# A change to a kernel

A Trainium2 kernel in raw Bass. Each change is traced through the code before it is run; then its result is given, and at the end why.

## The inputs

From the reference program:

~~~python
D_MODEL = 1024
BATCH = 1
SEQ = 256
DEPTH = 1
N_META = 16
NORM_EPS = 1e-6
DA_HEADS = 8
DA_HEAD_DIM = 64
DA_V_DIM = 2 * DA_HEAD_DIM
DA_QK = DA_HEADS * 2 * DA_HEAD_DIM
DA_V = DA_HEADS * DA_V_DIM
Q_BLOCK = 128
ALIBI_SLOPES = tuple(2.0 ** (-8.0 * (h + 1) / DA_HEADS) for h in range(DA_HEADS))
DN_HEADS = 8
DN_HEAD_DIM = 128
DN_QK = DN_HEADS * DN_HEAD_DIM
DN_V = DN_HEADS * DN_HEAD_DIM
DN_CONV = 4
DN_CHUNK = 64
N_GROUPS = 4
EXPERTS_PER_GROUP = 8
N_EXPERTS = N_GROUPS * EXPERTS_PER_GROUP
D_EXPERT = 256
TOP_K = 2
IN_SIZES = (DA_QK, DA_QK, DA_V, DN_QK, DN_QK, DN_V, DN_V, DN_HEADS, DN_HEADS, D_MODEL, D_MODEL)
IN_OFFSETS = tuple(int(s) for s in np.cumsum(IN_SIZES)[:-1])
W_IN_COLS = int(sum(IN_SIZES))
kernel_name = "hybrid_diffattn_gdn_hmoe_block"
F32 = jnp.float32
~~~

The reference program's inputs, by name, type and shape:

~~~text
x: float32 [1, 256, 1024]
meta_tokens: float32 [16, 1024]
norm1_w: float32 [1, 1024]
w_in: float32 [1, 1024, 9232]
lambda_q1: float32 [1, 64]
lambda_k1: float32 [1, 64]
lambda_q2: float32 [1, 64]
lambda_k2: float32 [1, 64]
da_subln_w: float32 [1, 128]
dn_conv_w: float32 [1, 4, 3072]
dn_A_log: float32 [1, 8]
dn_dt_bias: float32 [1, 8]
dn_norm_w: float32 [1, 128]
w_branch_attn: float32 [1, 1024, 1024]
w_branch_dn: float32 [1, 1024, 1024]
w_out: float32 [1, 1024, 1024]
norm2_w: float32 [1, 1024]
router_group_w: float32 [1, 1024, 4]
router_group_b: float32 [1, 4]
router_expert_w: float32 [1, 1024, 32]
router_expert_b: float32 [1, 32]
expert_w_gate: float32 [1, 32, 1024, 256]
expert_w_up: float32 [1, 32, 1024, 256]
expert_w_down: float32 [1, 32, 256, 1024]
final_norm_w: float32 [1024]
~~~

## The kernel

This version passes the check below. Parts that the changes do not touch are left out, as marked.

~~~python
from contextlib import ExitStack
import math
import concourse.bass as bass
from concourse import mybir
P = 128
D = 1024
NC = D // P
Q = P // 2
META = 16
SEQ = 256
L = META + SEQ
TT = SEQ // P
H = 8
# ... lines 14 to 21 left out
CAP = P // EPB
# ... lines 23 to 25 left out
NSS = 3 * H
# ... lines 27 to 40 left out
TSLOTS = 6
N_UNITS = len(TILES) // 2
V_NORM1, V_SUBLN, V_DNW, V_NORM2, V_CONV = 0, 8, 9, 10, 18
N_VEC = V_CONV + CONV * 3 * H
def hybrid_block(nc, x, meta_tokens, norm1_w, w_in, lambda_q1, lambda_k1, lambda_q2, lambda_k2, da_subln_w,
# ... lines 46 to 48 left out
    with ExitStack() as ctx:
        def sem(name):
            return ctx.enter_context(nc.semaphore(name))
# ... lines 52 to 54 left out
        bank = [ctx.enter_context(nc.psum_tensor(f"bank{i}", [P, 512], F32)) for i in range(8)]
        top = [0]
        def at(start, *shape):
# ... lines 58 to 67 left out
        def new(*shape):
            start = top[0]
            top[0] += math.prod(shape)
            assert top[0] <= FLOATS, top[0]
            return at(start, *shape)
# ... lines 73 to 77 left out
        S = at(spare + 4 * SEQ, H, P)
        ident, ones, tri, strict, causal_add = (new(P) for _ in range(5))
        block16 = new(P)
        ident_c, block16_c, off32_c, off64_c = (new(Q) for _ in range(4))
        tri16, causal_add16, spread16 = (new(P) for _ in range(3))
        own_head = new(H)
# ... lines 84 to 88 left out
        c_eps, c_one = (const[:, i:i + 1] for i in range(2))
        vec = new(P)
        lam_in, lam = new(4, 64), new(8)
        ssq, rstd = new(4), new(4)
# ... lines 93 to 99 stand in the diff
        uT_start = top[0]
        new(2 * NC, L)
        uT_hi, uT_lo = rounded("uT_hi", uT_start, NC, L), rounded("uT_lo", uT_start + NC * L, NC, L)
        dqk_start = top[0]
        dqT, dkT = new(H, L), new(H, L)
        dv_start = top[0]
        dv_tok, dvT_meta, dkT_meta = new(TT, H, P), new(H, META), new(H, META)
# ... lines 107 to 112 left out
        NPREP = 3
        dist, bias = new(TT, L), new(NPREP, L)
# ... lines 115 to 120 left out
        NACC = 3
# ... lines 122 to 130 left out
        NB = 8
        work = [[new(4, P) for _ in range(NB)] for _ in range(2)]
# ... lines 133 to 138 left out
        um = at(zone + 8 * 512, H, P)
# ... lines 140 to 169 left out
        x_in, vec_in, wba_in, small_in = sem("x_in"), sem("vec_in"), sem("wba_in"), sem("small_in")
        h_in, norms_in, stored = sem("h_in"), sem("norms_in"), sem("stored")
        slot_in = [sem(f"slot_in{i}") for i in range(SLOTS)]
        twin_in = {i: sem(f"twin_in{i}") for i in TWINS}
        ident_ready, const_ready = sem("ident_ready"), sem("const_ready")
        vec_T, vec_ready = sem("vec_T"), sem("vec_ready")
        ssq_ready, var_ready, rstd_ready, xn_ready = sem("ssq_ready"), sem("var_ready"), sem("rstd_ready"), sem("xn_ready")
        xT_ready, uT_ready = sem("xT_ready"), sem("uT_ready")
        ba_ready, ba_meta_ready, ba_spread, ba_logits = sem("ba_ready"), sem("ba_meta_ready"), sem("ba_spread"), sem("ba_logits")
        g_exp, g_ready, gc_ready, gc_copied, gate_cols = sem("g_exp"), sem("g_ready"), sem("gc_ready"), sem("gc_copied"), sem("gate_cols")
        cols_dve, lam_dot, lam_exp = sem("cols_dve"), sem("lam_dot"), sem("lam_exp")
        tile_ready, tile_copied, mixed = sem("tile_ready"), sem("tile_copied"), sem("mixed")
        tr_ready, tr_copied = sem("tr_ready"), sem("tr_copied")
        bias_ready, scores_ready, biased, nmax_ready, exp_ready, w_ready = (sem("bias_ready"), sem("scores_ready"), sem("biased"), sem("nmax_ready"), sem("exp_ready"), sem("w_ready"))
        o_ready, osq_ready, oss_ready = sem("o_ready"), sem("osq_ready"), sem("oss_ready")
        conv_ready, csig, silu_ready, csq_ready, css_ready, rs_ready, qk_ready, spread_ready, o_copied = (sem("conv_ready"), sem("csig"), sem("silu_ready"), sem("csq_ready"), sem("css_ready"), sem("rs_ready"), sem("qk_ready"), sem("spread_ready"), sem("o_copied"))
        gate_ready = sem("gate_ready")
        w_hi_ready, w_lo_ready, u_hi, u_lo = sem("w_hi_ready"), sem("w_lo_ready"), sem("u_hi"), sem("u_lo")
        yd_hi_ready, yd_lo_ready = sem("yd_hi_ready"), sem("yd_lo_ready")
        dn_pe = [sem("dn_pe_a"), sem("dn_pe_b")]
# ... lines 190 to 196 stand in the diff
        lgT_ps, lgT_ready, f_u2T_ps, f_u2T = sem("lgT_ps"), sem("lgT_ready"), sem("f_u2T_ps"), sem("f_u2T")
        logits_ready, r_exp_in, r_exp, assigned, ranked, routed = (sem("logits_ready"), sem("r_exp_in"), sem("r_exp"), sem("assigned"), sem("ranked"), sem("routed"))
        rank_ready, comb_ready, ovf_ready, ov_sum, ov_flag = sem("rank_ready"), sem("comb_ready"), sem("ovf_ready"), sem("ov_sum"), sem("ov_flag")
        picked, gathered, xg_a, xg_d, g_sig, hid_ready, hidT_ps, hidT_ready, down_a, down_d, combined = (
            sem(n) for n in ("picked", "gathered", "xg_a", "xg_d", "g_sig", "hid_ready", "hidT_ps", "hidT_ready",
                             "down_a", "down_d", "combined"))
        gate_used, up_used, down_used, pick_made, hid_step, f_step = sem("gate_used"), sem("up_used"), sem("down_used"), sem("pick_made"), sem("hid_step"), sem("f_step")
        f_in, f_h, f_sig, f_hT, f_y, f_acc, f_sum = (sem(n) for n in ("f_in", "f_h", "f_sig", "f_hT", "f_y", "f_acc", "f_sum"))
        ssq3_ready, var3_ready, rstd3_ready, out_ready = sem("ssq3_ready"), sem("var3_ready"), sem("rstd3_ready"), sem("out_ready")
# ... lines 206 to 218 left out
        def split_source(eng, q):
            n = SPLIT[q]
            u, half = divmod(n, 2)
# ... lines 222 to 248 left out
        def wait_tile_out(eng, n):
            kind = TILES[n][0]
            same = [i for i in range(n + 1) if (TILES[i][0] in BY_DVE) == (kind in BY_DVE)]
            eng.wait_ge(mixed if kind in BY_DVE else tile_copied, len(same))
# ... lines 253 to 262 left out
        def merge_rows(a, width):
            return a.unsqueeze(2).broadcast_to([P, a.shape[1], width])
        TR = []
        for h in range(H):
            TR.append(("v", h))
        for m in range(SLOTS_A):
            if 2 <= m < ATT_UNITS + 2:
                TR.append(("w", m - 2))
# ... lines 271 to 311 stand in the diff
        AFTER = 4
# ... lines 313 to 330 stand in the diff
            if what[0] == "half":
                n, half = what[1]
                if half == 0:
                    BEHIND.append(("split", n))
                else:
                    held.append(("tile", n))
            elif what[0] == "spread":
                BEHIND.append(what)
            else:
                BEHIND.append(what)
# ... lines 341 to 348 left out
        def _(sp):
# ... lines 350 to 452 left out
        def _(pool):
            n_step = [0]
            def link(ins):
                n_step[0] += 1
                ins.then_inc(pool_step, 1)
                pool.wait_ge(pool_step, n_step[0])
# ... lines 459 to 482 left out
            for q in range(2):
                rows, cols = slice(q * Q, (q + 1) * Q), slice(q * Q, (q + 1) * Q)
# ... lines 485 to 487 left out
                for b in range(2):
                    half = slice(q * Q + 32 * b, q * Q + 32 * b + 32)
# ... lines 490 to 514 left out
            def att_prep(i):
# ... lines 516 to 520 left out
                    pool.wait_ge(biased, i - NPREP + 1)
                nk = META + (t + 1) * P
                pool.tensor_scalar(bias[:, b, 0:nk], dist[:, t, 0:nk], 2.0 ** (-(h + 1)) / SCALE, 0.0,
                                   ALU.mult, ALU.add).then_inc(bias_ready, 1)
# ... lines 525 to 547 stand in the diff
            pool.wait_ge(rank_ready, 1)
            pool.tensor_scalar(eq, rank, float(CAP), None, ALU.is_ge).then_inc(routed, 1)
            pool.wait_ge(routed, 1)
# ... lines 551 to 553 left out
        def _(pe):
            pe.wait_ge(ident_ready, 1)
            for t in range(3):
                rows = P if t < TT else META
# ... lines 558 to 562 left out
                if t == 0:
                    pe.wait_ge(vec_in, 16 * 5)
                    pe.transpose(bank[0][:, 0:N_VEC], vec_rows[0:N_VEC, :], ident[0:N_VEC, 0:N_VEC]).then_inc(vec_T, 1)
            def ba_logit_products():
                pe.wait_ge(wba_in, 16)
                for t in range(3):
                    rows, c0 = (P, META + t * P) if t < TT else (META, 0)
# ... lines 570 to 573 left out
            def tile(n, chunks=range(NC)):
                kind, j = TILES[n]
                u, half = divmod(n, 2)
# ... lines 577 to 586 left out
                ps = bank[n % 2]
# ... lines 588 to 703 left out
            for m in range(SLOTS_A):
# ... lines 705 to 719 left out
                for i in spread_at(m):
                    spread(SPREAD.index(i))
            def dn(t, c, s):
# ... lines 723 to 730 stand in the diff
                    pe.wait_ge(gate_cols, 2)
                def each(o, lhsT, rhs, start=True, stop=True):
                    for h in range(n):
                        last = pe.matmul(o[:, h, :], lhsT(h), rhs(h), start=start, stop=stop)
                    return last
                if t == "meta":
                    kT = lambda h: dkT_meta.rearrange("p h i -> p (h i)")
                    vT = lambda h: dvT_meta.rearrange("p h i -> p (h i)")
                    col = lambda h: g[:, 2 * H:2 * H + 1]
                    lower = tri16
                else:
                    cols = slice(META + t * P, META + (t + 1) * P)
                    kT = lambda h: dkT[:, 4 * c + h, cols]
                    qT = lambda h: dqT[:, 4 * c + h, cols]
                    col = lambda h: g[:, t * H + 4 * c + h:t * H + 4 * c + h + 1]
                    lower = tri
                buf = lambda i: (lambda h: w[i][:, h, :])
                Xs, Ys, Zs = (bank[2 + 3 * c + i][:, 0:4 * Q].rearrange("p (h i) -> p h i", h=4) for i in range(3))
                def both(o, lhsT, rhs, quarters=(0, 1)):
                    for h in range(n):
                        for q in quarters:
                            rows = slice(q * Q, (q + 1) * Q)
                            last = pe.matmul(o[rows, h, :], lhsT[rows, h, :], rhs[rows, h, :], start=True, stop=True,
                                             tile_position=(q * Q, q * Q))
# ... lines 755 to 819 stand in the diff
                if what == "tile":
                    tile(arg)
                elif what == "half":
                    tile(arg[0], range(arg[1] * NC // 2, (arg[1] + 1) * NC // 2))
# ... lines 824 to 833 stand in the diff
            def piece_turn(i):
                pe.wait_ge(mixed, 16 + 2 * (i + 1))
                if i >= 2:
                    pe.wait_ge(hT_ready, i - 1)
                for k in range(2):
                    for t in range(TT):
                        last = pe.transpose(bank[4 + i % 2][:, (2 * k + t) * P:(2 * k + t + 1) * P],
                                            h_tok[:, t, (2 * i + k) * P:(2 * i + k + 1) * P], ident)
# ... lines 842 to 876 left out
            def wait_weights(pair, odd, s):
                before = 16 * (N_UNITS // TSLOTS) if s < TSLOTS else 0
# ... lines 879 to 969 left out
        def _(act):
# ... lines 971 to 977 left out
            def link(ins):
                n_step[0] += 1
                ins.then_inc(act_step, 1)
                act.wait_ge(act_step, n_step[0])
# ... lines 982 to 1004 left out
            def tile_out(n):
# ... lines 1006 to 1009 left out
                ps = bank[n % 2]
# ... lines 1011 to 1030 left out
                else:
# ... lines 1032 to 1034 left out
                    if kind == "gate":
                        act.activation(gx[:, k % 2, :], ps[:, 0:SEQ], ACT.Copy, scale=0.5)
                    last = act.activation(gs[:, k % 2, :], ps[:, 0:SEQ], ACT.Tanh, scale=0.5)
                last.then_inc(tile_copied, 1)
            def tr_out(key):
                act.wait_ge(tr_ready, TR_NO[key] + 1)
                kind, i = key
                ps = bank[4][:, :].rearrange("p (k e) -> p k e", e=P)
                if kind == "v":
# ... lines 1044 to 1050 stand in the diff
                        act.wait_ge(o_ready, i - 1)
                    act.activation(wT[0:META, i % 2, 0, :], ps[0:META, 0, :], ACT.Copy)
                    last = act.activation(wT[:, i % 2, 1:2 + t, :], ps[:, 1:2 + t, :], ACT.Copy)
                last.then_inc(tr_copied, 1)
# ... lines 1055 to 1057 left out
            for t in range(3):
                act.wait_ge(uT_ready, t + 1)
                act.activation(uT_hi[:, :, TOKENS[t]], uT[:, :, TOKENS[t]], ACT.Copy).then_inc(u_hi, 1)
            for n in range(FIRST["dq"]):
# ... lines 1062 to 1066 left out
                if n == 2:
                    act.wait_ge(lam_dot, 1)
                    act.activation(lam[:, 2:4], lam[:, 0:2], ACT.Exp).then_inc(lam_exp, 1)
# ... lines 1070 to 1073 left out
            def att_exp(i):
# ... lines 1075 to 1077 left out
                for m in range(2):
                    last = act.activation(prob[:, i % 2, m, 0:nk], prob[:, i % 2, m, 0:nk], ACT.Exp, scale=SCALE,
                                          bias=nmax[:, i % 2, m:m + 1], accum_out=rsum[:, i % 2, m:m + 1])
# ... lines 1081 to 1103 left out
            for m in range(SLOTS_A):
# ... lines 1105 to 1118 left out
                if m < ATT_UNITS:
                    att_exp(m)
                if 4 <= m < ATT_UNITS + 4 and m % 2 == 0:
                    att_sq((m - 4) // 2)
# ... lines 1123 to 1168 stand in the diff
                    for q in splits_at(arg):
                        split_high(q)
                elif what == "tile":
                    tile_out(arg)
# ... lines 1173 to 1179 stand in the diff
                else:
                    dn(*arg)
            for n in range(FIRST["yd"], len(TILES)):
                for q in splits_at(n):
                    split_high(q)
            act.dma_start(norm2_pc, norm2_w[0].rearrange("(p c) -> p c", c=NC)).then_inc(norms_in, 16)
            act.dma_start(fnorm_b, final_norm_w.unsqueeze(0).broadcast_to([P, D])).then_inc(norms_in, 16)
# ... lines 1187 to 1190 left out
            def root(into, ready, src, k):
                link(act.activation(into[:, k:k + 1], src[:, k:k + 1], ACT.Ln))
                act.activation(into[:, k:k + 1], into[:, k:k + 1], ACT.Exp, scale=-0.5).then_inc(ready, 1)
# ... lines 1194 to 1251 left out
        def _(dve):
            n_step = [0]
            def link(ins):
                n_step[0] += 1
                ins.then_inc(dve_step, 1)
                dve.wait_ge(dve_step, n_step[0])
            def mark(ins):
                n_step[0] += 1
                ins.then_inc(dve_step, 1)
            def follow():
                dve.wait_ge(dve_step, n_step[0])
# ... lines 1263 to 1281 left out
            for t in range(3):
                dve.wait_ge(xT_ready, t + 1)
                rows = P if t < TT else META
                for k in range(2):
                    ps = bank[2 + 2 * t + k][:, :].rearrange("p (c i) -> p c i", i=P)[:, :, 0:rows]
# ... lines 1287 to 1309 left out
            def logits_of_meta():
# ... lines 1311 to 1314 left out
                stt(tmp17, alog, -1.0, alog, ALU.mult, ALU.max).then_inc(ba_logits, 1)
# ... lines 1316 to 1318 left out
            def decays():
                dve.wait_ge(g_exp, 1)
                link(ts(beta, beta, 1.0, None, ALU.add))
                link(dve.reciprocal(beta, beta))
                ts(nbeta, beta, -1.0, None, ALU.mult)
                link(stt(sp, alog, 0.0, sp, ALU.max, ALU.add))
                stt(g, sp, -1.0, eA, ALU.mult, ALU.mult).then_inc(g_ready, 1)
            def decay_sums():
                dve.wait_ge(gc_ready, 1)
                dve.tensor_copy(gc2.rearrange("p a b -> p (a b)"), bank[5][:, 0:2 * NCOL]).then_inc(gc_copied, 1)
                dve.wait_ge(gc_copied, 1)
                ts(ngc, gc2[:, 0, :], -1.0, None, ALU.mult)
# ... lines 1331 to 1337 stand in the diff
            for n in range(FIRST["dq"]):
                split_lows(n)
                if n == 1:
                    lambda_dots()
# ... lines 1342 to 1351 left out
            def conv(c):
                wait_tile_out(dve, FIRST["dq"] + c)
                a, x_ = acc[:, c % NACC, :], cbuf[:, c % 2, :]
# ... lines 1355 to 1367 left out
            def scale_by(i):
                k = SPREAD.index(i)
                dve.wait_ge(spread_ready, k + 1)
                ps = spread_bank(k)
# ... lines 1372 to 1403 left out
            def tile_out(n):
                kind, j = TILES[n]
                ps = bank[n % 2][:, 0:SEQ]
# ... lines 1407 to 1422 left out
                else:
                    if j == 0:
                        dve.wait_ge(h_in, 16 * TT)
                    piece = h_tok[:, j % 2, (j // 2) * 256:(j // 2 + 1) * 256]
# ... lines 1427 to 1431 left out
            for m in range(SLOTS_A):
# ... lines 1433 to 1444 left out
                for i in spread_at(m):
                    scale_by(i)
                if m >= 24:
                    tile_out(FIRST["dq"] + m)
# ... lines 1449 to 1531 stand in the diff
                    split_lows(arg)
                elif what == "tile":
                    tile_out(arg)
# ... lines 1535 to 1541 stand in the diff
                    last.then_inc(yd_lo_ready, 1)
                else:
                    dn(*arg)
            def piece_out(i):
                dve.wait_ge(hT_ps, i + 1)
                tt(u2T[:, 2 * i:2 * i + 2, :], bank[4 + i % 2][:, :].rearrange("p (c i) -> p c i", c=2),
                   vec[:, V_NORM2 + 2 * i:V_NORM2 + 2 * i + 2].unsqueeze(2).broadcast_to([P, 2, SEQ]), ALU.mult).then_inc(hT_ready, 1)
# ... lines 1549 to 1569 left out
            def first(into, equal, n):
                keep, count = (keep4, pen_cum) if n == 4 else (keep32, cum)
                flat = lambda a: a.rearrange("p t k -> p (t k)")
# ... lines 1573 to 1679 left out
def kernel(**inputs):
# ... lines 1681 to 1686 left out
    for name in _INS:
        a = _np.ascontiguousarray(inputs[name])
        arrays[f"in_{name}_dram"] = a
        args.append(nc.dram_tensor(f"in_{name}_dram", a.shape, _mybir.dt.from_np(a.dtype), kind="ExternalInput").ap())
    for i, (shape, dtype) in enumerate(_OUTS):
        dt = _mybir.dt.from_np(_np.dtype(dtype))
        args.append(nc.dram_tensor(f"out_{i}_dram", shape, dt, kind="ExternalOutput").ap())
# ... lines 1694 to 1697 left out
~~~

## The check

Each version is built for the chip and then run in the instruction-level simulator with its race detector on. The run must end, and the outputs must be finite and agree with the reference within bounds. A version can fail by a data race, a semaphore race, a deadlock, NaN or inf, wrong values, a read of memory that it has not written, or a refusal by the build. The simulator fills memory that was never written with NaN and refuses most reads of bytes that still belong to an earlier tile.

## Change 1, to the kernel above

~~~diff
--- before.py
+++ after.py
@@ -93,7 +93,7 @@
         NCOL = 2 * H + 1
         blog, alog, dtb, eA, beta, g, sp, tmp17 = (new(NCOL) for _ in range(8))
         gc2 = new(2, NCOL)
-        egc, begc, kdec, egt, ngc, nbeta = (new(NCOL) for _ in range(6))
+        egc, nbegc, kdec, egt, ngc, nbeta = (new(NCOL) for _ in range(6))
         ba_meta = new(16)
         mx, rsum, rinv, nmax = (new(2, 2) for _ in range(4))
         top[0] = -(-top[0] // 8) * 8
@@ -190,7 +190,6 @@
         dn_dve = [sem("dn_dve_a"), sem("dn_dve_b")]
         dn_act = [sem("dn_act_a"), sem("dn_act_b")]
         dn_pool = [sem("dn_pool_a"), sem("dn_pool_b")]
-        dec_masked = [sem("dec_masked_a"), sem("dec_masked_b")]
         dve_step, act_step, pool_step = sem("dve_step"), sem("act_step"), sem("pool_step")
         ssq2_ready, var2_ready, rstd2_ready, u2_ready, hT_ps, hT_ready = (
             sem(n) for n in ("ssq2_ready", "var2_ready", "rstd2_ready", "u2_ready", "hT_ps", "hT_ready"))
@@ -271,41 +270,38 @@
             if m >= 16 + 2 and m - 2 < 24:
                 TR.append(("dv", m - 2 - 16))
         TR_NO = {k: i for i, k in enumerate(TR)}
-        STEPS = ["s0", "s1", "s2", "s3", "s4", "s5", "s6", "s7", "x1", "t1", "x2", "t2", "x3", "t3", "w", "v", "o", "q"]
+        STEPS = ["s0", "s1", "s2", "s3", "s4", "s5", "s6", "s7", "t1", "x2", "t2", "x3", "t3", "v", "o", "q"]
         META_STEPS = ["s0", "s1", "s2", "s3", "s4", "s5", "s6", "s7", "w", "m"]
-        DN = [("meta", 0, s) for s in META_STEPS]
-        for t in range(TT):
-            for s in STEPS:
-                DN += [(t, 0, s), (t, 1, s)]
-        WORKS = {
-            "pe": set(STEPS + META_STEPS),
-            "dve": {"s0", "s1", "s2", "s3", "s4", "s5", "s6", "s7", "t1", "t2", "x3", "t3", "q", "m"},
-            "act": {"s0", "s2", "s3", "s4", "s5", "s7", "x1", "x2", "w", "v", "o", "q", "m"},
-            "pool": {"s1", "s7", "t1", "q"},
+        GROUPS = [[("meta", 0, s)] for s in META_STEPS]
+        for s in STEPS[:-1]:
+            GROUPS.append([(0, 0, s), (0, 1, s)])
+        GROUPS += [[(1, 0, "s0"), (1, 1, "s0")], [(0, 0, "q"), (0, 1, "q")]]
+        for s in STEPS[1:]:
+            GROUPS.append([(1, 0, s), (1, 1, s)])
+        DN = [k for group in GROUPS for k in group]
+        SIGNALS = {
+            "dve": {"s0": ("masked", "a0"), "s1": ("a",), "s2": ("a16",), "s3": ("a2", "p"), "s4": ("a4",), "s5": ("a8",), "s6": ("t16",),
+                    "s7": ("kd", "bv"), "t1": ("t32",), "x2": ("r",), "t2": ("t64",), "x3": ("x3",), "t3": ("t128",), "w": ("um",),
+                    "m": ("m",), "o": ("state",), "q": ("normed",)},
+            "act": {"s0": ("decay", "grow"), "s2": ("at",), "s3": ("a2",), "s4": ("a4",), "s5": ("a8",), "s7": ("x1", "tt"),
+                    "x2": ("x2",), "v": ("v",), "m": ("m",), "o": ("sq", "kept"), "q": ("root",)},
+            "pool": {"s2": ("q_scaled",), "s5": ("off",), "q": ("gated",)},
         }
+        NOT_META, NOT_CHUNK, NOT_LAST = ("p", "grow", "x1", "q_scaled", "off"), ("bv",), ("kd", "state")
+        def signals(engine, t, step):
+            if engine == "pe":
+                return [step]
+            skip = NOT_META if t == "meta" else NOT_CHUNK + (NOT_LAST if t == TT - 1 else ())
+            return [name for name in SIGNALS[engine].get(step, ()) if name not in skip]
+        def count_of(engine, t, c, name):
+            made = [(chunk, name_) for chunk, chain, step in DN if chain == c for name_ in signals(engine, chunk, step)]
+            return made.index((t, name)) + 1
+        def wait_dn(eng, engine, t, c, name):
+            eng.wait_ge({"pe": dn_pe, "dve": dn_dve, "act": dn_act, "pool": dn_pool}[engine][c], count_of(engine, t, c, name))
         def small(c, i, half):
             return work[c][i].rearrange("p h (a e) -> p a (h e)", a=1)[:, 0, half * 4 * Q:(half + 1) * 4 * Q].rearrange("p (h e) -> p h e", e=Q)
         def diagonal(a, q):
             return a[q * Q:(q + 1) * Q, :, q * Q:(q + 1) * Q]
-        def works(engine, key):
-            t, _, s = key
-            if t == "meta":
-                if engine == "pool":
-                    return False
-                if engine in ("dve", "act") and s == "w":
-                    return engine == "dve"
-            if engine == "dve" and s == "o":
-                return t == 0
-            return s in WORKS[engine]
-        def done(engine, key, before=False):
-            chain = [k for k in DN if k[1] == key[1]]
-            upto = chain.index(key) + (0 if before else 1)
-            return sum(works(engine, k) for k in chain[:upto])
-        def wait_step(eng, engine, key, before=False):
-            sems = {"pe": dn_pe, "dve": dn_dve, "act": dn_act, "pool": dn_pool}[engine]
-            n = done(engine, key, before)
-            if n:
-                eng.wait_ge(sems[key[1]], n)
         every, first_half, rest = slice(None), slice(0, H // 2), slice(H // 2, H)
         RESULTS = [[(every, every, slice(0, SEQ - P)), (every, first_half, slice(SEQ - P, SEQ))],
                    [(every, rest, slice(SEQ - P, SEQ))]]
@@ -313,18 +309,16 @@
         filler = list(range(FIRST["dq"] + SLOTS_A, FIRST["yd"] - AFTER))
         after = list(range(FIRST["yd"] - AFTER, FIRST["yd"]))
         MIX_ORDER = []
-        groups = [[k] for k in DN if k[0] == "meta"]
-        pairs = [k for k in DN if k[0] != "meta"]
-        groups += [pairs[i:i + 2] for i in range(0, len(pairs), 2)]
-        given = 0
-        for i, group in enumerate(groups):
-            while given < 2 * len(filler) and given * (len(groups) - 4) < i * 2 * len(filler):
-                MIX_ORDER.append(("half", (filler[given // 2], given % 2)))
-                given += 1
+        BEHIND_GROUP = {"s0": 3, "t2": 2}
+        halves = [("half", (n, half)) for n in filler for half in range(2)]
+        for i, group in enumerate(GROUPS):
             MIX_ORDER += [("dn", k) for k in group]
             if i < H:
                 MIX_ORDER.append(("spread", N_DN + i))
-        MIX_ORDER += [("half", (filler[k // 2], k % 2)) for k in range(given, 2 * len(filler))]
+            count = BEHIND_GROUP.get(group[0][2], 1) - (1 if group[0] == ("meta", 0, "s0") else 0)
+            MIX_ORDER += halves[:count]
+            del halves[:count]
+        MIX_ORDER += halves
         BEHIND = []
         held = []
         for what in MIX_ORDER:
@@ -525,23 +519,25 @@
             for i in range(ATT_UNITS):
                 att_prep(i)
             def dn(t, c, s):
-                if not works("pool", (t, c, s)):
+                w = work[c]
+                hs = slice(4 * c, 4 * c + 4)
+                if t == "meta":
                     return
-                w = work[c]
-                n = 1 if t == "meta" else 4
-                hs = slice(4 * c, 4 * c + 4)
-                for engine in ("pe", "act", "dve"):
-                    wait_step(pool, engine, (t, c, s))
-                if s == "s1":
+                if s == "s2":
+                    wait_dn(pool, "pe", t, c, "s2")
+                    wait_dn(pool, "act", t, c, "grow")
                     q = dqT[:, hs, META + t * P:META + (t + 1) * P]
-                    last = pool.tensor_tensor(q, q, w[7][:, 0:n, :], ALU.mult)
-                elif s in ("s7", "t1"):
-                    mask = {"s7": off32_c, "t1": off64_c}[s]
-                    last = pool.tensor_tensor(small(c, 4, 0), small(c, 6, 1), mask.unsqueeze(1).broadcast_to([P, n, Q]), ALU.mult)
+                    pool.tensor_tensor(q, q, w[7], ALU.mult).then_inc(dn_pool[c], 1)
+                elif s == "s5":
+                    wait_dn(pool, "pe", t, c, "s5")
+                    wait_dn(pool, "act", t, c, "at")
+                    pool.tensor_tensor(small(c, 4, 0), small(c, 6, 1), off32_c.unsqueeze(1).broadcast_to([P, 4, Q]), ALU.mult)
+                    pool.tensor_tensor(small(c, 4, 1), small(c, 6, 1), off64_c.unsqueeze(1).broadcast_to([P, 4, Q]),
+                                       ALU.mult).then_inc(dn_pool[c], 1)
                 elif s == "q":
+                    wait_dn(pool, "dve", t, c, "normed")
                     y = gateT[:, hs, t * P:(t + 1) * P]
-                    last = pool.tensor_tensor(y, y, w[7][:, 0:n, :], ALU.mult)
-                last.then_inc(dn_pool[c], 1)
+                    pool.tensor_tensor(y, y, w[5], ALU.mult).then_inc(dn_pool[c], 1)
             for what, arg in BEHIND:
                 if what == "dn":
                     dn(*arg)
@@ -723,8 +719,7 @@
                 w = work[c]
                 X, Y, Z = (bank[2 + 3 * c + i][:, :].rearrange("p (h i) -> p h i", h=4) for i in range(3))
                 n = 1 if t == "meta" else 4
-                for engine in ("act", "dve", "pool"):
-                    wait_step(pe, engine, (t, c, s), before=True)
+                need = lambda engine, *names: [wait_dn(pe, engine, t, c, name) for name in names]
                 if (t, c, s) == DN[0]:
                     pe.wait_ge(tr_copied, len(TR))
                     pe.wait_ge(qk_ready, N_DN)
@@ -755,65 +750,105 @@
                     return last
                 T, TT_, X_ = small(c, 6, 0), small(c, 5, 1), small(c, 5, 0)
                 if s == "s0":
+                    if t == 1:
+                        wait_dn(pe, "dve", 0, c, "state")
+                        wait_dn(pe, "act", 0, c, "kept")
+                    elif t == 0:
+                        wait_dn(pe, "dve", "meta", 0, "m")
+                        wait_dn(pe, "act", "meta", 0, "m")
+                        if c == 1:
+                            pe.wait_ge(qk_ready, NSS)
                     each(X, lambda h: col(h).broadcast_to([P, P]), lambda h: lower)
                     last = each(Y, kT, kT)
                 elif s == "s1":
+                    need("dve", "a0")
+                    if t == 1:
+                        wait_dn(pe, "act", 0, c, "root")
                     for h in range(n):
-                        last = pe.transpose(X[:, h, :], w[1][:, h, :], ident)
+                        for q in range(2):
+                            rows = slice(q * Q, (q + 1) * Q)
+                            last = pe.matmul(Zs[rows, h, :], w[1][rows, h, rows], ident_c[rows, :], start=True, stop=True,
+                                             tile_position=(q * Q, q * Q))
+                elif s == "s2":
+                    need("dve", "a")
+                    last = both(Ys, small(c, 2, 0), ident_c.unsqueeze(1).broadcast_to([P, 4, Q]))
                     if t != "meta":
-                        last = each(Z, kT, qT)
-                elif s == "s2":
-                    for h in range(n):
-                        last = pe.transpose(Y[:, h, :], w[2][:, h, :], ident)
+                        need("act", "grow")
+                        last = each(X, kT, qT)
                 elif s == "s3":
-                    both(Xs, small(c, 4, 0), small(c, 4, 1))
-                    last = both(Zs, small(c, 4, 1), small(c, 4, 0))
+                    need("dve", "a16")
+                    both(Zs, small(c, 4, 0), small(c, 4, 1))
+                    last = both(Ys, small(c, 4, 1), small(c, 4, 0))
                 elif s == "s4":
+                    need("act", "a2")
+                    need("dve", "a2")
+                    both(Zs, small(c, 5, 0), small(c, 5, 1))
                     both(Ys, small(c, 5, 0), T)
-                    both(Xs, small(c, 5, 1), small(c, 5, 0))
-                    last = both(Zs, small(c, 5, 0), small(c, 5, 1))
+                    if t != "meta":
+                        need("dve", "p")
+                    last = both(Xs, small(c, 5, 1), small(c, 5, 0))
                 elif s == "s5":
+                    need("act", "a4")
+                    need("dve", "a4")
                     both(Ys, small(c, 4, 0), T)
                     last = both(Xs, small(c, 4, 1), small(c, 4, 0))
                 elif s == "s6":
+                    need("act", "a8")
+                    need("dve", "a8")
                     last = both(Zs, small(c, 5, 0), T)
                 elif s == "s7":
-                    both(Xs, T, ident_c.unsqueeze(1).broadcast_to([P, 4, Q]))
-                    for h in range(n):
-                        last = pe.transpose(Y[:, h, :], kT(h), ident)
-                    if t == "meta":
-                        last = pe.transpose(Z[:, 0, :], vT(0), ident)
-                elif s in ("x1", "x2"):
-                    last = both(Zs, small(c, 4, 0), T)
-                elif s in ("t1", "t2"):
-                    both(Xs, X_, TT_)
-                    last = both(Zs, TT_, X_, (0, 1) if s == "t1" else (0,))
+                    need("dve", "t16")
+                    last = both(Xs, T, ident_c.unsqueeze(1).broadcast_to([P, 4, Q]))
+                    if t != "meta":
+                        need("pool", "off")
+                        last = both(Zs, small(c, 4, 0), T)
+                    else:
+                        pe.transpose(Z[:, 0, :], vT(0), ident)
+                    if t != TT - 1:
+                        for h in range(n):
+                            last = pe.transpose(Y[:, h, :], kT(h), ident)
+                elif s == "t1":
+                    need("act", "x1", "tt")
+                    both(Zs, TT_, X_)
+                    last = both(Xs, X_, TT_)
+                elif s == "x2":
+                    need("dve", "t32")
+                    both(Zs, small(c, 4, 1), T)
+                    last = each(Y, kT, lambda h: S[:, 4 * c + h, :])
+                elif s == "t2":
+                    need("act", "x2")
+                    both(Zs, TT_, X_, (0,))
+                    last = both(Xs, X_, TT_)
                 elif s == "x3":
+                    need("dve", "t64")
                     for h in range(n):
                         last = pe.matmul(Zs[Q:P, h, :], w[1][0:Q, h, Q:P], T[0:Q, h, :], start=True, stop=True, tile_position=(0, Q))
                 elif s == "t3":
+                    need("dve", "x3")
                     for h in range(n):
                         last = pe.matmul(Xs[0:Q, h, :], X_[Q:P, h, :], w[0][Q:P, h, Q:P], start=True, stop=True, tile_position=(Q, 0))
                 elif s == "w":
-                    if t == "meta":
-                        last = pe.matmul(Z[:, 0, :], w[0][:, 0, :], w[3][:, 0, :], start=True, stop=True)
-                    else:
-                        last = each(X, buf(2), buf(0))
+                    need("act", "tt")
+                    need("dve", "bv")
+                    last = pe.matmul(Z[:, 0, :], w[0][:, 0, :], w[2][:, 0, :], start=True, stop=True)
                 elif s == "m":
+                    need("dve", "um")
                     for half in range(2):
                         last = pe.matmul(bank[2 + half][:, :], w[7][:, 0, :], um[:, 4 * half:4 * half + 4, :],
                                          start=True, stop=True)
                 elif s == "v":
-                    for h in range(n):
-                        pe.matmul(Z[:, h, :], w[0][:, h, :], w[4][:, h, :], start=True, stop=False)
-                        last = pe.matmul(Z[:, h, :], w[6][:, h, :], S[:, 4 * c + h, :], start=False, stop=True)
+                    need("dve", "t128")
+                    last = each(Z, buf(0), buf(2))
                 elif s == "o":
+                    need("act", "v")
+                    need("pool", "q_scaled")
                     for h in range(n):
                         pe.matmul(Y[:, h, :], S[:, 4 * c + h, :], qT(h), start=True, stop=False)
                         last = pe.matmul(Y[:, h, :], w[5][:, h, :], w[3][:, h, :], start=False, stop=True)
                     if t < TT - 1:
                         last = each(X, buf(7), buf(5))
                 elif s == "q":
+                    need("act", "sq")
                     last = pe.matmul(Z, ones, w[6], start=True, stop=True)
                 last.then_inc(dn_pe[c], 1)
             for what, arg in MIX_ORDER:
@@ -824,10 +859,6 @@
                 elif what == "spread":
                     spread(arg)
                 else:
-                    if arg == (0, 1, "s0"):
-                        pe.wait_ge(qk_ready, NSS)
-                        wait_step(pe, "dve", ("meta", 0, "m"))
-                        wait_step(pe, "act", ("meta", 0, "m"))
                     dn(*arg)
             for n in range(FIRST["yd"], FIRST["out"]):
                 tile(n)
@@ -1044,7 +1075,11 @@
                     act.activation(v_meta[0:META, i, :], ps[0:META, 0, :], ACT.Copy)
                     last = act.activation(v_tok[:, :, i, :], ps[:, 1:3, :], ACT.Copy)
                 elif kind == "dv":
-                    last = act.activation(dv_tok[:, :, i, :], ps[:, 1:3, :], ACT.Copy)
+                    if i == 0:
+                        act.wait_ge(g_ready, 1)
+                    for t in range(TT):
+                        k = t * H + i
+                        last = act.activation(dv_tok[:, t, i, :], ps[:, 1 + t, :], ACT.Copy, scale=beta[:, k:k + 1])
                 else:
                     h, t = divmod(i, TT)
                     if i >= 2:
@@ -1123,46 +1158,58 @@
                 if m == 20:
                     roots()
             def dn(t, c, s):
-                if not works("act", (t, c, s)):
-                    return
                 w = work[c]
                 X, Y, Z = (bank[2 + 3 * c + i][:, :].rearrange("p (h i) -> p h i", h=4) for i in range(3))
+                Xs, Ys, Zs = (bank[2 + 3 * c + i][:, 0:4 * Q].rearrange("p (h i) -> p h i", h=4) for i in range(3))
                 n = 1 if t == "meta" else 4
-                Xs, Zs = (bank[2 + 3 * c + i][:, 0:4 * Q].rearrange("p (h i) -> p h i", h=4) for i in (0, 2))
-                if s == "q" and c == 0:
-                    act.preload_act_table_set("natural_log_exp_and_others")
-                wait_step(act, "pe", (t, c, s))
+                done = lambda ins: ins.then_inc(dn_act[c], 1)
                 if s == "s0":
-                    act.wait_ge(dec_masked[c], {"meta": 1, 0: 2 - c, 1: 3 - c}[t])
-                    if t != "meta":
-                        act.activation(w[7][:, 0:n, :], X[:, 0:n, :], ACT.Exp)
+                    wait_dn(act, "dve", t, c, "masked")
                     for h in range(n):
                         k = 2 * H if t == "meta" else t * H + 4 * c + h
                         last = act.activation(w[0][:, h, :], w[0][:, h, :], ACT.Exp, bias=ngc[:, k:k + 1])
+                    done(last)
+                    if t != "meta":
+                        done(act.activation(w[7], X, ACT.Exp))
                 elif s == "s2":
-                    for q in range(2):
-                        last = act.activation(small(c, 6, 1)[q * Q:(q + 1) * Q, 0:n, :], diagonal(Y, q)[:, 0:n, :], ACT.Copy)
-                elif s in ("s3", "s4", "s5"):
-                    last = act.activation(small(c, 4 if s == "s4" else 5, 0)[:, 0:n, :], Xs[:, 0:n, :], ACT.Copy)
-                elif s == "s7" and t == "meta":
-                    for q in range(2):
-                        last = act.activation(diagonal(w[0], q)[:, 0:n, :], Xs[q * Q:(q + 1) * Q, 0:n, :], ACT.Copy)
+                    wait_dn(act, "pe", t, c, s)
+                    done(act.activation(small(c, 6, 1)[:, 0:n, :], Ys[:, 0:n, :], ACT.Copy))
+                elif s == "s3":
+                    wait_dn(act, "pe", t, c, s)
+                    if t == 1:
+                        wait_dn(act, "pool", 0, c, "gated")
+                    done(act.activation(small(c, 5, 0)[:, 0:n, :], Zs[:, 0:n, :], ACT.Copy))
+                elif s in ("s4", "s5"):
+                    wait_dn(act, "pe", t, c, s)
+                    done(act.activation(small(c, 4 if s == "s4" else 5, 0)[:, 0:n, :], Xs[:, 0:n, :], ACT.Copy))
                 elif s == "s7":
-                    last = act.activation(small(c, 5, 1)[:, 0:n, :], Xs[:, 0:n, :], ACT.Copy)
-                elif s in ("x1", "x2"):
-                    last = act.activation(small(c, 5, 0)[:, 0:n, :], Zs[:, 0:n, :], ACT.Copy)
-                elif s == "w" and t != "meta":
-                    last = act.activation(w[6][:, 0:n, :], X[:, 0:n, :], ACT.Copy, scale=-1.0)
+                    wait_dn(act, "pe", t, c, s)
+                    if t == "meta":
+                        for q in range(2):
+                            last = act.activation(diagonal(w[0], q)[:, 0:n, :], Xs[q * Q:(q + 1) * Q, 0:n, :], ACT.Copy)
+                        done(last)
+                    else:
+                        done(act.activation(small(c, 5, 0), Zs, ACT.Copy))
+                        done(act.activation(small(c, 5, 1), Xs, ACT.Copy))
+                elif s == "x2":
+                    wait_dn(act, "pe", t, c, s)
+                    done(act.activation(small(c, 5, 0), Zs, ACT.Copy))
                 elif s == "v":
-                    last = act.activation(w[5][:, 0:n, :], Z[:, 0:n, :], ACT.Copy)
+                    wait_dn(act, "pe", t, c, s)
+                    done(act.activation(w[5], Z, ACT.Copy))
                 elif s == "m":
-                    last = act.activation(S[:, 0:4, :], X, ACT.Copy)
+                    wait_dn(act, "pe", t, c, s)
+                    done(act.activation(S[:, 0:4, :], X, ACT.Copy))
                 elif s == "o":
-                    last = act.activation(w[6][:, 0:n, :], Y[:, 0:n, :], ACT.Square)
+                    wait_dn(act, "pe", t, c, s)
+                    done(act.activation(w[6], Y, ACT.Square))
+                    done(act.activation(w[3], Y, ACT.Copy))
                 elif s == "q":
-                    link(act.activation(w[7][:, 0:n, :], Z[:, 0:n, :], ACT.Ln, scale=1.0 / P, bias=c_eps))
-                    last = act.activation(w[7][:, 0:n, :], w[7][:, 0:n, :], ACT.Exp, scale=-0.5)
-                last.then_inc(dn_act[c], 1)
+                    if c == 0:
+                        act.preload_act_table_set("natural_log_exp_and_others")
+                    wait_dn(act, "pe", t, c, s)
+                    link(act.activation(w[5], Z, ACT.Ln, scale=1.0 / P, bias=c_eps))
+                    done(act.activation(w[5], w[5], ACT.Exp, scale=-0.5))
             act.wait_ge(qk_ready, N_DN)
             for what, arg in BEHIND:
                 if what == "split":
@@ -1173,7 +1220,7 @@
                 elif what == "spread":
                     pass
                 elif what == "result":
-                    wait_step(act, "pool", (TT - 1, arg, "q"))
+                    wait_dn(act, "pool", TT - 1, arg, "gated")
                     for part in RESULTS[arg]:
                         last = act.activation(yd_hi[part], gateT[part], ACT.Copy)
                     last.then_inc(yd_hi_ready, 1)
@@ -1331,7 +1378,7 @@
                 tt(kdec, gc2[:, 1, :], gc2[:, 0, :], ALU.subtract).then_inc(gc_copied, 1)
             def decay_products():
                 dve.wait_ge(gate_cols, 1)
-                tt(begc, beta, egc, ALU.mult).then_inc(gate_cols, 1)
+                tt(nbegc, nbeta, egc, ALU.mult).then_inc(gate_cols, 1)
             def split_lows(n):
                 for q in splits_at(n):
                     split_low(q)
@@ -1449,83 +1496,100 @@
                 if m >= 22:
                     split_lows(FIRST["dq"] + m)
             def dn(t, c, s):
-                if not works("dve", (t, c, s)):
-                    return
                 w = work[c]
-                X, Y, Z = (bank[2 + 3 * c + i][:, :].rearrange("p (h i) -> p h i", h=4)[:, 0:1 if t == "meta" else 4, :] for i in range(3))
                 n = 1 if t == "meta" else 4
+                X, Y, Z = (bank[2 + 3 * c + i][:, :].rearrange("p (h i) -> p h i", h=4)[:, 0:n, :] for i in range(3))
+                Xs, Ys, Zs = (bank[2 + 3 * c + i][:, 0:4 * Q].rearrange("p (h i) -> p h i", h=4)[:, 0:n, :] for i in range(3))
                 k0 = 2 * H if t == "meta" else t * H + 4 * c
                 hs = slice(4 * c, 4 * c + 4)
-                per_head = lambda v: v[:, k0:k0 + n].unsqueeze(2).broadcast_to([P, n, P])
-                if s == "s2":
-                    wait_step(dve, "dve", (t, c, "s1"))
-                else:
-                    wait_step(dve, "pe", (t, c, s))
+                per_head = lambda v, width: v[:, k0:k0 + n].unsqueeze(2).broadcast_to([P, n, width])
+                each_head = lambda m: m.unsqueeze(1).broadcast_to([P, n, m.shape[1]])
                 b = lambda i: w[i][:, 0:n, :]
-                each_head = lambda m: m.unsqueeze(1).broadcast_to([P, n, P])
-                Xs, Ys, Zs = (bank[2 + 3 * c + i][:, 0:4 * Q].rearrange("p (h i) -> p h i", h=4)[:, 0:n, :] for i in range(3))
-                T = small(c, 6, 0)[:, 0:n, :]
+                piece = lambda i, half: small(c, i, half)[:, 0:n, :]
+                T = piece(6, 0)
+                done = lambda ins: ins.then_inc(dn_dve[c], 1)
+                of_pe = lambda: wait_dn(dve, "pe", t, c, s)
                 if s == "s0":
-                    mask = causal_add16 if t == "meta" else causal_add
-                    tt(b(0), X, mask.unsqueeze(1).broadcast_to([P, n, P]), ALU.add).then_inc(dec_masked[c], 1)
-                    wait_step(dve, "act", (t, c, s))
-                    link(tt(b(1), Y, b(0), ALU.mult))
-                    last = tt(b(1), b(1), each_head(strict), ALU.mult)
+                    of_pe()
+                    done(tt(b(0), X, each_head(causal_add16 if t == "meta" else causal_add), ALU.add))
+                    mark(tt(b(1), Y, each_head(strict), ALU.mult))
+                    wait_dn(dve, "act", t, c, "decay")
+                    follow()
+                    done(tt(b(1), b(1), b(0), ALU.mult))
                 elif s == "s1":
-                    last = tt(b(2), X, per_head(nbeta), ALU.mult)
+                    of_pe()
+                    done(tt(piece(2, 0), Zs, per_head(nbeta, Q), ALU.mult))
+                elif s == "s2":
+                    wait_dn(dve, "dve", t, c, "a")
+                    if t == 1:
+                        wait_dn(dve, "pe", 0, c, "q")
+                    link(tt(piece(4, 0), piece(2, 0), each_head(block16_c), ALU.mult))
+                    tt(T, piece(4, 0), each_head(ident_c), ALU.add)
+                    wait_dn(dve, "act", t, c, "at")
+                    done(tt(piece(4, 1), piece(6, 1), each_head(block16_c), ALU.mult))
+                elif s == "s3":
+                    of_pe()
+                    if t == 1:
+                        wait_dn(dve, "pool", 0, c, "gated")
+                    done(dve.tensor_copy(piece(5, 1), Ys))
                     if t != "meta":
-                        last = tt(b(3), Z, b(0), ALU.mult)
-                elif s == "s2":
-                    a16 = small(c, 4, 0)[:, 0:n, :]
-                    for q in range(2):
-                        mark(tt(a16[q * Q:(q + 1) * Q], diagonal(b(2), q),
-                                block16_c[q * Q:(q + 1) * Q, :].unsqueeze(1).broadcast_to([Q, n, Q]), ALU.mult))
-                    follow()
-                    tt(T, a16, ident_c.unsqueeze(1).broadcast_to([P, n, Q]), ALU.add)
-                    wait_step(dve, "act", (t, c, s))
-                    last = tt(small(c, 4, 1)[:, 0:n, :], small(c, 6, 1)[:, 0:n, :], block16_c.unsqueeze(1).broadcast_to([P, n, Q]), ALU.mult)
-                elif s == "s3":
-                    last = dve.tensor_copy(small(c, 5, 1)[:, 0:n, :], Zs)
+                        done(tt(b(3), X, b(0), ALU.mult))
                 elif s == "s4":
-                    dve.tensor_copy(small(c, 4, 1)[:, 0:n, :], Zs)
-                    last = tt(T, Ys, T, ALU.add)
+                    of_pe()
+                    dve.tensor_copy(piece(4, 1), Zs)
+                    done(tt(T, Ys, T, ALU.add))
                 elif s == "s5":
-                    last = tt(T, Ys, T, ALU.add)
+                    of_pe()
+                    done(tt(T, Ys, T, ALU.add))
                 elif s == "s6":
-                    last = tt(T, Zs, T, ALU.add)
+                    of_pe()
+                    done(tt(T, Zs, T, ALU.add))
                 elif s == "s7":
-                    last = tt(b(7), Y, per_head(kdec), ALU.mult)
+                    if t != TT - 1:
+                        of_pe()
+                        if t == 0:
+                            wait_dn(dve, "pool", t, c, "q_scaled")
+                        done(tt(b(7), Y, per_head(kdec, P), ALU.mult))
                     if t == "meta":
-                        last = tt(b(3), Z, per_head(beta), ALU.mult)
-                    else:
-                        last = tt(b(2), Y, per_head(begc), ALU.mult)
+                        done(tt(b(2), Z, per_head(beta, P), ALU.mult))
                 elif s == "t1":
-                    turned = small(c, 5, 1)[:, 0:n, :]
-                    tt(turned, Xs, turned, ALU.add)
-                    last = tt(T, Zs, T, ALU.add)
+                    of_pe()
+                    tt(T, Zs, T, ALU.add)
+                    done(tt(piece(5, 1), Xs, piece(5, 1), ALU.add))
+                elif s == "x2":
+                    of_pe()
+                    for h in range(n):
+                        last = stt(w[2][:, h, :], Y[:, h, :], nbegc[:, k0 + h:k0 + h + 1], dv_tok[:, t, 4 * c + h, :], ALU.mult, ALU.add)
+                    done(last)
                 elif s == "t2":
+                    of_pe()
                     tt(T[0:Q], Zs[0:Q], T[0:Q], ALU.add)
                     for q in range(2):
                         rows = slice(q * Q, (q + 1) * Q)
-                        last = tt(diagonal(b(0), q), Xs[rows], small(c, 5, 1)[rows, 0:n, :], ALU.add)
+                        last = tt(diagonal(b(0), q), Xs[rows], piece(5, 1)[rows], ALU.add)
+                    done(last)
                 elif s == "x3":
-                    last = tt(small(c, 5, 0)[Q:P], Zs[Q:P], per_head(nbeta)[Q:P, :, 0:Q], ALU.mult)
+                    of_pe()
+                    done(tt(piece(5, 0)[Q:P], Zs[Q:P], per_head(nbeta, Q)[Q:P], ALU.mult))
                 elif s == "t3":
-                    dve.tensor_copy(b(0)[0:Q, :, Q:P], Xs[0:Q])
-                    last = tt(b(4), dv_tok[:, t, hs, :], per_head(beta), ALU.mult)
+                    of_pe()
+                    done(dve.tensor_copy(b(0)[0:Q, :, Q:P], Xs[0:Q]))
                 elif s == "w":
-                    last = tt(um, Z[:, 0, :].unsqueeze(1).broadcast_to([P, H, P]),
-                              own_head.unsqueeze(2).broadcast_to([P, H, P]), ALU.mult)
+                    of_pe()
+                    done(tt(um, Z[:, 0, :].unsqueeze(1).broadcast_to([P, H, P]),
+                            own_head.unsqueeze(2).broadcast_to([P, H, P]), ALU.mult))
                 elif s == "m":
-                    last = dve.tensor_copy(S[:, 4:8, :], bank[3][:, :].rearrange("p (h i) -> p h i", h=4))
-                elif s == "o":
+                    of_pe()
+                    done(dve.tensor_copy(S[:, 4:8, :], bank[3][:, :].rearrange("p (h i) -> p h i", h=4)))
+                elif s == "o" and t == 0:
+                    of_pe()
                     for h in range(n):
                         last = stt(S[:, 4 * c + h, :], S[:, 4 * c + h, :], egt[:, k0 + h:k0 + h + 1], X[:, h, :], ALU.mult, ALU.add)
+                    done(last)
                 elif s == "q":
-                    wait_step(dve, "act", (t, c, s))
+                    wait_dn(dve, "act", t, c, "root")
                     flat = lambda a: a.rearrange("p h i -> p (h i)")
-                    last = stt(flat(b(7)), flat(Y), vec[:, V_DNW:V_DNW + 1], flat(b(7)), ALU.mult, ALU.mult)
-                last.then_inc(dn_dve[c], 1)
+                    done(stt(flat(b(5)), flat(b(3)), vec[:, V_DNW:V_DNW + 1], flat(b(5)), ALU.mult, ALU.mult))
             dve.wait_ge(tr_copied, len(TR))
             for what, arg in BEHIND:
                 if what == "split":
@@ -1535,7 +1599,7 @@
                 elif what == "spread":
                     scale_by(SPREAD[arg])
                 elif what == "result":
-                    wait_step(dve, "pool", (TT - 1, arg, "q"))
+                    wait_dn(dve, "pool", TT - 1, arg, "gated")
                     dve.wait_ge(yd_hi_ready, arg + 1)
                     for part in RESULTS[arg]:
                         last = tt(yd_lo[part], gateT[part], yd_hi[part].bitcast(F32), ALU.subtract)
~~~

### Trace

1. The diff in order.
 - `begc` becomes `nbegc`, same size. `dec_masked` goes.
 - STEPS falls to 16 names. `GROUPS` puts (1,s0) before (0,q). `SIGNALS`, `count_of` and `wait_dn` replace `works`, `done` and `wait_step`.
 - `MIX_ORDER` gives 1 to 3 halves per group.
 - Pool: q scaling at s2, both off masks at s5, gating from w[5].
 - PE: transpose of diagonals in s1, banks redistributed, K·S product in x2.
 - ACT: `dv_tok` scaled by `beta`; w[3] kept copy; root in w[5].
 - DVE: compact `a`, residual in w[2], product in x3 and copy in t3 as before.

2. Do increments match `SIGNALS`? DVE meta: s0 2, s1 1, s2 1, s3 1 (`p` skipped), s4, s5, s6 1 each, s7 2, w 1, m 1, total 12. Code: `done` twice in s0, twice in s7 for meta, once elsewhere. Chunk 0: s3 gives 2, s7 gives `kd` only, o gives `state`. Chunk 1: s7 and o give none, and `if t != TT - 1` and `s == "o" and t == 0` agree. ACT: s0 is decay then grow, in that order; meta s7 gives one. x1 then tt, sq then kept match. Pool: none on meta, then s2, s5, q. Each count is an index in the chain's own `DN` order, in which all engines walk `BEHIND`. The counts agree.

3. Is s0 safe at the chunk seams? Chain 0 uses banks 2,3,4, chain 1 banks 5,6,7. At t=0 PE waits meta `m` of DVE (bank 3) and ACT (bank 2), and c=1 waits `qk_ready, NSS`, which replaces the removed block. At t=1 it waits `state` (X read) and `kept` (Y read). ACT writes w[7] after `masked`, hence after PE s0, which follows PE o (reader of `buf(7)`). DVE overwrites w[0] and w[1] after PE s0(1), later than v and x3. `mark` then `follow()` covers the in-place product on w[1].

4. s1 and s2. PE s1 writes Zs from `w[1][rows, h, rows]` and `ident_c[rows, :]`, 64x64 blocks at (0,0) and (64,64); the output is the transposed diagonal block, later scaled by `nbeta` as before. At t=1, Z is still being read by the root of chunk 0? `wait_dn(act, 0, c, "root")` answers that. PE s2 writes Ys after `a` (DVE had read Y before `a0`) and X after `grow`. Pool multiplies q only after PE s2, so K·q uses the unscaled q. DVE writes T into w[6] at t=1: `wait_dn(dve, "pe", 0, c, "q")` protects the squares.

5. s3. PE writes Zs and Ys after `a16`; `a16` follows ACT's `at`, so Ys is free. ACT takes Zs to piece 5,0 and DVE takes Ys to 5,1, the same products as the old X/Z pair. At t=1 w[5] holds the gate factor of chunk 0: both engines wait `gated`. Does DVE's write of w[3] kill the kept copy? `normed` of chunk 0 is an earlier DVE instruction in `DN` order, and the wait for `gated` comes first. X is read for `p`; PE s4 writes Xs only after `need("dve", "p")`.

6. s4 to s7. s4: Zs after ACT a2, Ys after DVE a2. s5 needs both a4, s6 both a8. Pool at s5 overwrites both halves of w[4] after PE s5, their last reader, and reads 6,1 after `at`. s7 writes Xs (ACT a8 was needed in s6), Zs after t16 and `off`, and Y, last read in s5. For t=1 `last` is the Zs product, so `last.then_inc` is defined and last in order. `kd` on chunk 0 waits `q_scaled` before overwriting w[7].

7. Meta. w uses w[0] and w[2]; `bv` writes w[2] after PE s7, and PE w needs `tt` and `bv`. m writes banks 2 and 3 after `um`, which follows `kd` (Y read), while `tt` covers X. Chain 0 only, so `("meta", 0)` counts are right.

8. t1 to t3. t1 writes Zs and Xs after `x1` and `tt`. x2 needs t32, then writes Zs and Y; Y's reader `kd` precedes t32. t2 needs ACT x2, and X was read before t32. x3 follows t64, t3 follows `x3`, v follows t128. During x2 ACT reads Z while DVE reads Y: different banks, so no collision of the kind the Trainium skill's page "PSUM — Partial Sum Buffer" describes.

9. Is the algebra kept? Formerly T·(beta v) minus T·(beta e^g K)·S. Now r = Y·`nbegc` + `dv_tok`, with Y = K·S, `nbegc` = -beta·e^g, `dv_tok` already times beta, then Z = w[0]^T·r. Equal. The column is `k = t * H + i`, matching `k0 + h`. The meta path reads `dvT_meta`, unscaled, and multiplies by beta itself; beta is applied once on each path. S at t=1 is covered by `state`. The stt has one PSUM tensor input, which is legal.

10. Who writes `beta` before ACT reads it? `decays()` links the reciprocal and ends with `g_ready`; ACT waits `g_ready` at i == 0, m about 18. Where `decays()` is called on DVE is left out; a call later than the slots DVE must finish first would hang, but nothing printed shows that. `scale` as a [P,1] fp32 pointer is an ACTIVATE form that "ScalarE: Activation LUTs" in the Trainium skill describes.

11. v, o, q. ACT writes w[5] after PE v; 5,1 was read by DVE t2 and 5,0 by PE t3. PE o needs `v` and `q_scaled`. ACT squares into w[6] and copies into w[3] after PE o, reader of w[3]. PE q writes Z after `sq`. Root goes to w[5] after PE q, past PE o's reads; Ln to Exp is linked. DVE waits `root`, which counts past `kept`. Pool then reads w[5].

12. Can the new order hang? PE s1(1) waits root(0), from ACT (0,q), after PE (0,q); PE (0,q) stands before (1,s1) and needs only `sq`. Pool (0,q) precedes its (1,s2). Every wait points to an earlier entry. Halves: 49 places over 42 groups, at most three behind one group, so in these places tile n+2 starts only behind a later dn group; any halves left over follow behind the last group (`MIX_ORDER += halves`). The release of `held` and the number of filler tiles are in lines left out. `gateT` is filled by fillers, which must come early enough for Pool's gating in q.

13. Other uses of `begc`, `wait_step` or `dec_masked` in omitted lines cannot be seen; all printed uses are replaced.

14. Nothing printed breaks. The riskiest new access is the write of w[5] in s3 of chunk 1 while Pool may still gate chunk 0; `wait_dn(..., "pool", 0, c, "gated")` on both ACT and DVE closes it. The remaining doubt lies in filler pacing and the place of `decays()`. The forecast is a pass.

Verdict before the run: it passes the check (chance of passing: 82 in 100).

### Result

The version passed the check. It also gave the right result on a Trainium2 chip.

## Why change 1 passed

A near version deadlocked:

~~~text
DeadlockException: Deadlock detected!
simulate(): machine quiescent with 34 timeline(s) still parked — deadlock:
  core 0 I-249: parked on SemWait { wait: SyncWait { sync_type: semaphore, id: 149, ant_name: Some("tile_ready"), wait_mode: sem_ge_imm, wait_value: Some(68), wait_reg: None }, receive_overhead_ns: 0 }
  core 0 I-3356: parked on SemWait { wait: SyncWait { sync_type: semaphore, id: 151, ant_name: Some("mixed"), wait_mode: sem_ge_imm, wait_value: Some(1), wait_reg: None }, receive_overhead_ns: 29 }
[cut]
~~~

From that version to this one:

~~~diff
--- before.py
+++ after.py
@@ -281,21 +281,20 @@
         DN = [k for group in GROUPS for k in group]
         SIGNALS = {
-            "pe": {"meta": META_STEPS, "chunk": STEPS},
-            "dve": {"meta": ["masked", "a0", "a", "a16", "a2", "a4", "a8", "t16", "kd", "bv", "um", "m"],
-                    "chunk": ["masked", "a0", "a", "a16", "a2", "p", "a4", "a8", "t16", "kd", "t32", "r", "t64", "x3", "t128", "state", "normed"]},
-            "act": {"meta": ["decay", "at", "a2", "a4", "a8", "tt", "m"],
-                    "chunk": ["decay", "grow", "at", "a2", "a4", "a8", "x1", "tt", "x2", "v", "sq", "kept", "root"]},
-            "pool": {"meta": [], "chunk": ["q_scaled", "off", "gated"]},
+            "dve": {"s0": ("masked", "a0"), "s1": ("a",), "s2": ("a16",), "s3": ("a2", "p"), "s4": ("a4",), "s5": ("a8",), "s6": ("t16",),
+                    "s7": ("kd", "bv"), "t1": ("t32",), "x2": ("r",), "t2": ("t64",), "x3": ("x3",), "t3": ("t128",), "w": ("um",),
+                    "m": ("m",), "o": ("state",), "q": ("normed",)},
+            "act": {"s0": ("decay", "grow"), "s2": ("at",), "s3": ("a2",), "s4": ("a4",), "s5": ("a8",), "s7": ("x1", "tt"),
+                    "x2": ("x2",), "v": ("v",), "m": ("m",), "o": ("sq", "kept"), "q": ("root",)},
+            "pool": {"s2": ("q_scaled",), "s5": ("off",), "q": ("gated",)},
         }
-        ONLY_FIRST = ("kd", "state")
+        NOT_META, NOT_CHUNK, NOT_LAST = ("p", "grow", "x1", "q_scaled", "off"), ("bv",), ("kd", "state")
+        def signals(engine, t, step):
+            if engine == "pe":
+                return [step]
+            skip = NOT_META if t == "meta" else NOT_CHUNK + (NOT_LAST if t == TT - 1 else ())
+            return [name for name in SIGNALS[engine].get(step, ()) if name not in skip]
         def count_of(engine, t, c, name):
-            n = 0
-            for chunk in (["meta"] if c == 0 else []) + list(range(TT)):
-                names = SIGNALS[engine]["meta" if chunk == "meta" else "chunk"]
-                if chunk == TT - 1:
-                    names = [x_ for x_ in names if x_ not in ONLY_FIRST]
-                if chunk == t:
-                    return n + names.index(name) + 1
-                n += len(names)
+            made = [(chunk, name_) for chunk, chain, step in DN if chain == c for name_ in signals(engine, chunk, step)]
+            return made.index((t, name)) + 1
         def wait_dn(eng, engine, t, c, name):
             eng.wait_ge({"pe": dn_pe, "dve": dn_dve, "act": dn_act, "pool": dn_pool}[engine][c], count_of(engine, t, c, name))
~~~

The easiest place to break is the new issue order: `GROUPS` puts `(1, 0, "s0")` and `(1, 1, "s0")` before `(0, 0, "q")` and `(0, 1, "q")`. Every `wait_dn` wait is a count on one semaphore per engine and chain, so counts must follow issue order. `made = [... for chunk, chain, step in DN if chain == c ...]` does so.

The near version added up whole chunks: `n += len(names)` counted chunk 0's `normed` before chunk 1's `masked`. In chain 0, DVE makes 12 signals for meta and 16 for chunk 0 before its `q`, so `masked` of chunk 1 is signal 29. The near version makes ACT wait for 30. Signal 30 is `a0`, which DVE gives only after waiting for ACT's `decay`; ACT cannot give it. That is a cycle, and chain 1 is off by one in the same way (17 against 18).

The printed part of the message, which is cut, names only `tile_ready` at 68 and `mixed` at 1, not this pair. Those are likely waits downstream of the stalled mixing loop. The deciding rule comes from the code: a `wait_dn` value should be the signal's position in its engine's issue order, and it must not be one that the engine reaches only after a later signal of the waiter.

The trace in hindsight. The forecast was right. Step 2 decided it: "Each count is an index in the chain's own `DN` order", with meta's 12 DVE signals, which recount correctly. Step 12 says that every wait points to an earlier entry. That is too strong: in `s0` ACT waits for `masked` and DVE waits for `decay`, both of the same entry. These do not form a cycle, since DVE signals `masked` before it waits for `decay`. Its 49 places over 42 groups also recount.

One detail of step 2 is false: not all engines walk `BEHIND`, since PE walks `MIX_ORDER`. The printed code appends the `dn` entries to `BEHIND` in the order of `MIX_ORDER`, so the counts still hold. Step 14 ranks the w[5] reuse as riskiest. That reuse is real and closed, but the near version broke on the s0/q interleaving instead.

Step 10 (the place of `decays()`), step 12 (release of `held`, number of fillers, `gateT` filled early enough) and step 13 (uses of removed names) rested on left-out lines. The pass settles these for the simulator, and the chip run separately gave the right result.

To carry over. When a change moves one chunk's step ahead of another's on shared counting semaphores, recompute each wait value from the actual issue order of the signalling engine, especially at the steps that swapped.
